# A change to a kernel

A Trainium2 kernel in raw Bass. Each change is traced through the code before it is run; then its result is given, and at the end why.

## The inputs

From the reference program:

~~~python
D_MODEL = 2048
BATCH = 1
SEQ = 256
DEPTH = 1
CHUNK = 64
EPS = 1e-6
S5_GROUPS = 32
S5_GROUP_DIM = 16
S5_WIDTH = S5_GROUPS * S5_GROUP_DIM
S5_STATE = 64
S5_DT_MIN = 1e-3
S5_DT_MAX = 1e-1
HG_HEADS = 6
HG_DK = 128
HG_DV = 128
HG_KEY_WIDTH = HG_HEADS * HG_DK
HG_WIDTH = HG_HEADS * HG_DV
ML_HEADS = 4
ML_DH = 192
ML_WIDTH = ML_HEADS * ML_DH
ML_CONV = 4
MIX_WIDTH = S5_WIDTH + HG_WIDTH + ML_WIDTH
N_BRANCH = 3
FFN_DIM = 5632
FFN_CONV = 3
IN_WIDTHS = (S5_WIDTH,
             HG_KEY_WIDTH, HG_KEY_WIDTH,
             HG_WIDTH, HG_WIDTH,
             ML_WIDTH, ML_WIDTH, ML_WIDTH,
             ML_HEADS, ML_HEADS,
             N_BRANCH * D_MODEL)
IN_TOTAL = 12040
_first_inputs = first_inputs
_narrow_inputs = first_inputs
MLA_HEADS = 8
Q_LORA = 512
KV_LORA = 512
QK_NOPE = 128
QK_ROPE = 64
V_DIM = 128
ROPE_THETA = 10000.0
Q_BLOCK = 128
DIL_HEADS = 8
DIL_DIM = 128
DIL_PATTERNS = ((128, 1), (512, 4), (2048, 16))
DIL_BLOCK = 64
N_BRANCH_2 = 2
def setup_inputs(seed=0):
    out = dict(first_inputs(seed))
    for name, value in second_inputs(seed + 1).items():
        if name != "x":
            out[name + "_2"] = value
    return out
def setup_inputs(seed=0):
    import zlib
    import numpy as np
    out = dict(_drawn_inputs(seed))
    spreads = {}
    factors = {'g_mix_2': 8.0,
     'b_gate_2': 8.0,
     'g_cq_2': 8.0,
     'w_uq_2': 8.0,
     'g_ckv_2': 8.0,
     'w_ukv_2': 6.286,
     'g_q_nope_2': 8.0,
     'g_q_rope_2': 8.0,
     'g_k_nope_2': 8.0,
     'g_k_rope_2': 8.0,
     'g_q_dil_2': 64.0,
     'g_k_dil_2': 64.0,
     'w_o_mla_2': 6.285,
     'g_ffn_2': 29.765}
    for name, (base, spread) in spreads.items():
        noise = np.random.default_rng([zlib.crc32(name.encode()), seed]).standard_normal(out[name].shape)
        drawn = base * np.exp(spread * noise) if base else spread * noise
        out[name] = __import__('jax').numpy.asarray(drawn.astype(out[name].dtype))
    for name, factor in factors.items():
        out[name] = (out[name] * factor).astype(out[name].dtype)
    return out
~~~

## The kernel

This version passes the check below. Parts that the changes do not touch are left out, as marked.

~~~python
from contextlib import ExitStack
import numpy as np
import concourse.bass as bass
from concourse import mybir
F32 = mybir.dt.float32
R32 = mybir.dt.float32r
I32 = mybir.dt.int32
ALU = mybir.AluOpType
ACT = mybir.ActivationFunctionType
AX = mybir.AxisListType
P = 128
T = 256
TB = T // P
D = 2048
KT = D // P
EPS = 1e-6
RING = 4
UNIT = KT * P
AHEAD = 2
# ... lines 20 to 33 left out
SPLIT_UP = 34
# ... lines 35 to 61 left out
GATES, HALF = 48, UNIT // 2
# ... lines 63 to 67 left out
def gate_tile(c):
    for first, last, at in ((0, 20, 62), (20, 38, 28), (38, 46, 82), (46, 48, 90)):
        if first <= c < last:
            return at + c - first
GATE_TILE = {gate_of(c): gate_tile(c) for c in range(GATES)}
# ... lines 73 to 76 left out
        self.sem, self.base, self.i, self.per, self.k = sem, 0, None, 0, 0
    def add(self, n=1):
        self.k += n
    def value(self):
        if self.i is None or self.per == 0:
            return self.base + self.k
        return self.i * self.per + (self.base + self.k)
# ... lines 84 to 91 left out
        self.landed, self.rounded, self.lowered, self.consumed, self.drained = (
            [Count(s) for s in sems] for sems in (landed, rounded, lowered, consumed, drained))
    def next(self, drained=True, split=False):
# ... lines 95 to 97 left out
        before, free = self.consumed[s].value(), self.drained[s].value()
# ... lines 99 to 115 left out
    def skip(self, n, drained=True, split=False):
# ... lines 117 to 131 left out
def build(nc, t, out):
    with ExitStack() as ctx:
        def sb(name, shape, dt=F32):
            return ctx.enter_context(nc.sbuf_tensor(name, shape, dt))
        def alias(name, base, shape, at=0, more=0):
            return nc.alloc_sbuf_tensor_at(name, shape, R32, offset=base + at * T * 4 + more)
        ring = sb("ring", [P, RING, UNIT])
        ring_base = nc.sbuf_base - RING * UNIT * 4
        xT = sb("xT", [P, KT, T])
        hT = sb("hT", [P, KT, T])
        hT_base = nc.sbuf_base - KT * T * 4
        vec = sb("vec", [P, VCOLS])
        cst = sb("cst", [P, 3, P])
        pick = sb("pick", [P, 3, 2 * HEADS - 1])
        w_if = sb("w_if", [P, KT, 32 + ML])
        ones = sb("ones", [P, P])
        acol = sb("acol", [P, TB, ML])
        lb = sb("lb", [P, 4, HG])
        s5c = sb("s5c", [P, 16, S5_STATES])
        s5p = sb("s5p", [P, S5_STEPS, 2, S5_STATES])
        small = sb("small", [P, 2, 8])
        xms = sb("xms", [P, T])
        xrs = sb("xrs", [P, T])
        xtmp = sb("xtmp", [P, T])
        sb("arena_pad", [P, -nc.sbuf_base % 128 // 4])
        ARENA = nc.sbuf_bytes_remaining // 4 // 16 * 16
        arena = sb("arena", [P, ARENA])
        arena_base = nc.sbuf_base - ARENA * 4
        def tiles(at, n):
            assert at + n * T <= ARENA, (at + n * T, ARENA)
            return arena[:, at:at + n * T].rearrange("p (k t) -> p k t", t=T)
        w_low = alias("w_low", ring_base, [P, RING, UNIT])
        w_high = alias("w_high", arena_base, [P, RING, UNIT], 94, W_SHIFT)
        mix_high, mix_low = (alias(f"mix_{n}", arena_base, [P, KT, T], a) for n, a in (("high", 46), ("low", 62)))
        in2_early = alias("in2_early", hT_base, [P, 8, 2, T])
        in2_mid = alias("in2_mid", arena_base, [P, 3, 2, T], 88)
        in2_next = alias("in2_next", arena_base, [P, 1, 2, T], 127)
        in2_late = alias("in2_late", arena_base, [P, KT - LATE, 2, T], 0)
        in2 = [part[:, k] for part, n in ((in2_early, 8), (in2_mid, 3), (in2_next, 1), (in2_late, KT - LATE))
               for k in range(n)]
        in2_high, in2_low = [x[:, 0] for x in in2], [x[:, 1] for x in in2]
        out_both = alias("out_both", arena_base, [P, 2, KT, T], 46)
# ... lines 174 to 180 stand in the diff
        y2_all, y2_band = alias("y2_all", arena_base, [P, HEADS, T], 0), alias("y2_band", arena_base, [P, HEADS, T], 26)
        y2_low = alias("y2_low", arena_base, [P, 26, T], 0)
        up_early, up_late = alias("up_early", hT_base, [P, 8, 2, T]), alias("up_late", arena_base, [P, 8, 2, T], 78)
        ups = [part[:, k] for part in (up_early, up_late) for k in range(8)]
        acts_both = alias("acts_both", arena_base, [P, 2, FF_TILES, T], 0)
        acts_low, acts_high = acts_both[:, 0], acts_both[:, 1]
        MT = tiles(0, M_TILES)
        VN = arena[:, 34 * T:46 * T].rearrange("p (b h c) -> p b h c", b=TB, c=P)
        W = 94 * T
        CONV, CA, QH, KH = tiles(78 * T, 6), MT[:, CX0:CX0 + 6], tiles(W + 6 * T, 6), tiles(W + 12 * T, 6)
        rows = arena[0:ML, W + 18 * T:W + 24 * T].rearrange("p (k t) -> p k t", t=T)
        MB, TH = tiles(W + 24 * T, 4), tiles(W + 28 * T, 4)
        PM = arena[:, W:W + 6 * T].rearrange("p (h c) -> p h c", h=ML)
        HH, MSQ = CA, QH
        HK, HPR, HX1 = tiles(W, 6), tiles(W + 6 * T, 6), tiles(W + 12 * T, 6)
        HX0, HF, HQ = MT[:, CX0:CX0 + 6], MT[:, F0:F0 + 6], MT[:, Q0:Q0 + 6]
        PD = tiles(W + 18 * T, 6)
        PO = arena[:, W + 24 * T:W + 27 * T].rearrange("p (h c) -> p h c", h=HG)
        hmask = arena[:, W + 33 * T:W + 37 * T].bitcast(I32).rearrange("p (l c) -> p l c", l=8)
        HO, HSQ = HX1, HX0
        SR, SI = tiles(W, 4), tiles(W + 4 * T, 4)
        turns = [(tiles(82 * T, 4), tiles(86 * T, 4))] + [(tiles(W + 16 * T, 4), tiles(W + 20 * T, 4))] * 3
        tmp_r, tmp_i = tiles(W + 24 * T, 4), tiles(W + 28 * T, 4)
        GA = tiles(W + 33 * T, 4)
        s5_b, s5_c = arena[:, 12 * T:16 * T], arena[:, W + 12 * T:W + 16 * T]
        c_re, c_im, c_new, c_tmp = (arena[:, a * T:(a + 2) * T].rearrange("p (n c) -> p n c", c=S5_ROWS)
                                    for a in (106, 108, 102, 104))
        powers = arena[:, 90 * T:94 * T].rearrange("p (j n a) -> p j n a", j=4, a=S5_SIDE)
        ACTS = tiles(0, FF_TILES)
        cv = tiles(127 * T, 4)
        sum2, square2 = arena[:, 129 * T:130 * T], arena[:, 130 * T:131 * T]
        final_rs, mix2_rs = arena[:, 42 * T:43 * T], arena[:, 43 * T:44 * T]
        in2_rs = arena[:, 44 * T:45 * T]
        P2 = tiles(8 * T, 26)
        VD = arena[:, 34 * T:42 * T].rearrange("p (b h c) -> p b h c", b=TB, c=P)
# ... lines 216 to 218 left out
        VM = arena[:, 86 * T:94 * T].rearrange("p (b h c) -> p b h c", b=TB, c=P)
# ... lines 220 to 228 left out
        bank = [ctx.enter_context(nc.psum_tensor(f"bank{i}", [P, 2, T], F32)) for i in range(4)]
# ... lines 230 to 232 left out
        def sem(name):
            return ctx.enter_context(nc.semaphore(name))
# ... lines 235 to 237 left out
        consumed = [sem(f"unit_consumed{s}") for s in range(RING)]
        drained = [sem(f"bank_drained{s}") for s in range(RING)]
        x_landed = [sem(f"x_landed{g}") for g in range(4)]
        gain_landed, vec_landed, cst_landed = sem("mix_norm_landed"), sem("vec_landed"), sem("cst_landed")
        start_rounded, start_lowered = sem("start_rounded"), sem("start_lowered")
        start_squared, start_summed = sem("start_squared"), sem("start_squares_summed")
        factor_turned, mix_done, h_normed = sem("token_factor_turned"), sem("mix_function_done"), sem("h_normalised")
        hmask_landed, band_landed, x_stored = sem("hmask_landed"), sem("band_landed"), sem("x_stored")
        ones_set = sem("ones_set")
        dve_chain, act_chain = sem("dve_chain"), sem("act_chain")
        norm_squared, norm_summed = sem("norm_squared"), sem("norm_summed")
        norm_mean, norm_rooted, norm_done = sem("norm_mean"), sem("norm_rooted"), sem("norm_done")
        norm_rows, norm_spread = sem("norm_rows_ready"), sem("norm_rows_spread")
        conv_ready, conv_act, qk_ready = sem("ml_conv_ready"), sem("ml_conv_act"), sem("ml_qk_ready")
        if_summed, rows_abs, rows_log, rows_ready, rows_thr = (sem("ml_if_summed"), sem("ml_rows_abs"),
                                                               sem("ml_rows_log"), sem("ml_rows_ready"),
                                                               sem("ml_rows_threshold"))
        cast_done, cast_taken = sem("ml_broadcast_done"), sem("ml_broadcast_taken")
        ml_scored, ml_arg, ml_exp, ml_p = sem("ml_scored"), sem("ml_arg"), sem("ml_exp"), sem("ml_p")
        ml_den_taken = sem("ml_den_taken")
        ml_den, ml_rden, ml_num, ml_h = sem("ml_den"), sem("ml_rden"), sem("ml_num"), sem("ml_h")
        ml_done = sem("ml_done")
        hg_x, hg_scored, hg_taken, hg_out, hg_kept = (sem("hg_x"), sem("hg_scored"), sem("hg_taken"),
                                                      sem("hg_out"), sem("hg_kept"))
        hg_done = sem("hg_done")
        lb_arg, lb_exp = sem("hg_bound_arg"), sem("hg_bound_exp")
        s5_arg, s5_fn = sem("s5_arg"), sem("s5_function")
        s5_fed, s5_in, s5_states = sem("s5_fed"), sem("s5_input_turned"), sem("s5_states")
        s5_c_made = sem("s5_output_matrix_made")
        s5_pre, s5_gelu = sem("s5_pre"), sem("s5_gelu")
        s5_gate, s5_done = sem("s5_gate"), sem("s5_done")
        s5_b_landed, s5_c_landed, s5_out = sem("s5_b_landed"), sem("s5_c_landed"), sem("s5_out")
        h_rounded, h_lowered = sem("h_rounded"), sem("h_lowered")
        half_landed = [sem(f"half_landed{s}") for s in range(RING)]
        half_rounded = [sem(f"half_rounded{s}") for s in range(RING)]
        half_lowered = [sem(f"half_lowered{s}") for s in range(RING)]
# ... lines 274 to 279 stand in the diff
        y_rounded, y_lowered = sem("y_rounded"), sem("y_lowered")
        y2_rounded, y2_lowered = sem("y2_rounded"), sem("y2_lowered")
        raw_rounded, raw_lowered = sem("raw_rounded"), sem("raw_lowered")
        raw_squared, raw_summed = sem("raw_squared"), sem("raw_squares_summed")
        acts_rounded, acts_lowered = sem("acts_rounded"), sem("acts_lowered")
        last_acts_lowered = sem("last_acts_lowered")
        down_drained = [sem(f"down_drained{b}") for b in range(2)]
        at_scored, at_max, at_exp, at_p = sem("at_scored"), sem("at_max"), sem("at_exp"), sem("at_p")
        at_turned, at_pt, at_out, at_kept = sem("at_turned"), sem("at_pt"), sem("at_out"), sem("at_kept")
        at_bias = sem("at_bias")
        in2_made, gate2_summed, gate2_done = sem("in2_made"), sem("gate2_summed"), sem("gate2_done")
        key_turned = sem("key_rope_turned")
        block = ctx.enter_context(nc.Block())
# ... lines 293 to 298 stand in the diff
            return pick[:, part, HEADS - 1 - h:2 * HEADS - 1 - h]
        def each_tile(sq, n):
            return [[(picked(k), sq[:, k])] for k in range(n)]
        blk32, ident, causal = cst[:, 0], cst[:, 1], cst[:, 2]
        def spread(h, n):
            return ident[0:n, h:h + 1].broadcast_to([n, P])
        squares = [xrs, xtmp]
        X_NORM = dict(src=xT, ms=xms, rs=xrs, groups=[None], n=D)
        NORMS = [
            X_NORM,
            dict(src=HH, sq=MSQ, rows=ML, n=ML_DH, groups=[
                [(picked(h, 1 + a // 64 if b - a < P else 0), MSQ[:, k]) for k, a, b, _ in PIECES[h]]
                for h in range(ML)]),
            dict(src=HO, sq=HSQ, rows=HG, groups=each_tile(HSQ, HG), n=P),
            X_NORM,
            X_NORM,
            X_NORM,
            dict(src=CQ, sq=SQE[:, 0:4], ms=MSE, rs=RSE, groups=all_tiles(SQE[:, 0:4], 4), n=512),
            dict(src=CKV, sq=SQE[:, 4:8], ms=MSE, rs=RSE, groups=all_tiles(SQE[:, 4:8], 4), n=512),
            dict(src=QD, sq=SQE, rows=HEADS, groups=each_tile(SQE, HEADS), n=P),
            dict(src=KD, sq=SQE, rows=HEADS, groups=each_tile(SQE, HEADS), n=P),
            dict(src=KR, sq=SQE[:, 0:2], ms=MSE, rs=RSE, n=64,
                 groups=[[(blk32, SQE[:, 0]), (blk32, SQE[:, 1])]]),
            dict(src=QR, sq=RS[:, 4:8], ms=MS[:, 0:2], rs=RS[:, 0:2], n=64,
                 groups=[[(blk32, RS[:, 4 + g]), (blk32, RS[:, 6 + g])] for g in range(2)]),
            dict(src=QN, sq=SQ, rows=HEADS, groups=each_tile(SQ, HEADS), n=P),
            dict(src=KN, sq=SQ, rows=HEADS, groups=each_tile(SQ, HEADS), n=P),
            X_NORM,
        ]
        N_CQ, N_CKV, N_QD, N_KD, N_KR, N_QR, N_QN, N_KN = range(6, 14)
        SCORES, TURNED, OUTPUT = [2, 3, 0], 6, 7
        def latent_banks(j):
            return 0 if j % 2 == 0 else 2
        @block.sync
        def _(sp):
# ... lines 334 to 365 left out
            halves = Units(half_landed, half_rounded, half_lowered, half_consumed, drained)
            def load_half(src, cols=HALF, after=None):
                s, _, before, _, _ = halves.next(False)
# ... lines 369 to 374 left out
            def load_gate(c):
                m, n = gate_of(c)
                for half in range(2):
                    load_half(t["w_gates"][KT * m + n][:, half * HALF:(half + 1) * HALF])
            for part in range(2):
                for half in range(2):
                    c = slice(half * 4 * ML_DH, (half + 1) * 4 * ML_DH)
# ... lines 382 to 390 left out
            for c in range(21, GATES - 1):
                load_gate(c)
            free = [c.value() for c in halves.consumed]
            load_gate(GATES - 1)
            free[2:] = [c.value() for c in halves.consumed[2:]]
            for half in range(2):
                load_half(t["w_glu"][0][:, half * HALF:(half + 1) * HALF])
            glu = [c.value() for c in halves.consumed[0:2]]
# ... lines 399 to 436 left out
        def _(pe):
# ... lines 438 to 442 left out
            def mm(o, lhsT, rhs, first=True, last=True):
                return nc.tensor.matmul(o, lhsT, rhs, start=first, stop=last)
# ... lines 445 to 607 left out
            for j in range(1, RING):
                unit_split(project_split(mix_highs, mix_lows, at=RING))
                if j == 2:
                    norm[0] += 1
                    pe.wait_ge(ones_set, 1)
                    pe.wait_ge(start_summed, 1)
                    for k in range(4):
                        last = mm(bank[RING][:, 1], ones[:], hT[:, k], k == 0, k == 3)
                    last.then_inc(norm_summed, 1)
            for j in range(RING):
                unit_split(project_split(mix_highs, mix_lows), bank_used=False)
            unit_split(project_split(mix_highs, mix_lows))
            pe.wait_ge(cst_landed, 48)
            pe.wait_ge(norm_done, 1)
            turn_factor(xrs)
            unit_split(project_split(mix_highs, mix_lows))
            for g in range(3):
                tokens(g % 2 == 1, mix_highs, mix_lows)
            rounds_split(6, project_split(mix_highs, mix_lows))
            pe.wait_ge(h_normed, KT)
            for k in range(KT):
                last = mm(bank[7][0:32 + ML, 0], w_if[:, k], hT[:, k], k == 0, k == KT - 1)
            last.then_inc(if_summed, 1)
            halves = Units(half_landed, half_rounded, half_lowered, half_consumed, drained)
            halves.drained = units.drained
            def take_half():
                s, there, _, _, _ = halves.next(False)
                pe.wait_ge(half_landed[s], there)
                return s
            def gate():
                at = (halves.pos + 1) % RING
                free = halves.drained[at].value()
                if free > 0:
                    pe.wait_ge(drained[at], free)
                for half in range(2):
                    s, _, _, _, _ = halves.next(half == 1, True)
# ... lines 644 to 651 stand in the diff
                        last = mm(bank[at][:, 0], half_low[:, s, c], h_high[:, k], False, k == KT - 1)
                    last.then_inc(half_consumed[s], 1)
            pe.wait_ge(conv_act, 1)
            for part in range(2):
                if part:
                    pe.wait_ge(qk_ready, 1)
                for h in range(ML):
                    if h % 2 == 0:
                        s = take_half()
                    for o, q0, q1, e in PIECES[h]:
                        for n, (k, _, _, _) in enumerate(PIECES[h]):
                            c = (2 * (h % 2) + n) * ML_DH + e
                            last = mm(bank[4 + o // 2][q0:q1, o % 2], half_raw[:, s, c:c + q1 - q0], CA[:, k],
                                      n == 0, n == 1)
                    if h % 2:
                        last.then_inc(half_consumed[s], 1)
            pe.wait_ge(h_lowered, RING)
            gate()
            pe.wait_ge(rows_ready, 1)
            pe.wait_ge(qk_ready, 2)
            for b in range(TB):
                mm(bank[4][:, 0, b * ML:(b + 1) * ML], rows[:, 2, b * P:(b + 1) * P], ident[0:ML, 0:ML])
            for h in range(ML):
                last = mm(bank[5 + h // 2][:, h % 2], spread(h, ML), rows[:, 3])
            last.then_inc(cast_done, 1)
            gate()
            pe.wait_ge(rows_thr, 1)
            pe.wait_ge(cast_taken, 1)
            for h in range(ML):
                last = mm(bank[5 + h // 2][:, h % 2], spread(h, ML), rows[:, 5])
            last.then_inc(cast_done, 1)
            gate()
            pe.wait_ge(cast_taken, 2)
            for h in range(ML):
                for b in range(TB):
                    for n, (k, p0, p1, _) in enumerate(PIECES[h]):
# ... lines 688 to 773 left out
            for c in range(GATES_FED, GATES):
# ... lines 775 to 959 left out
        def _(act):
# ... lines 961 to 985 left out
            def round_weights(cols):
                s, there, _, _, _ = ahead.next(False, split=True)
                act.wait_ge(landed[s], there)
                A(w_high[:, s, 0:cols], ring[:, s, 0:cols], ACT.Copy).then_inc(rounded[s], 1)
# ... lines 990 to 995 left out
            def tokens(dst, g, split, factor=None, first=False):
# ... lines 997 to 1003 left out
                for b in range(TB):
                    A(dst[:, b, 4 * g:4 * g + 4].rearrange("p h c -> p (h c)"), bank_row[banks[b]],
                      ACT.Copy, scale=1.0 if factor is None else factor[:, b, 0:1]).then_inc(drained[banks[b]], 1)
            def round_merged(n, high, whole):
                s, _, _, _, free = units.next()
                act.wait_ge(drained[s], free + 1)
                A(high[:, n], whole[:, n], ACT.Copy).then_inc(merged_rounded, 1)
            def merge(high, whole, split):
                if not split:
                    ahead.skip(units.pos + KT - ahead.pos, False)
                for n in range(KT):
                    if split or n >= KT - AHEAD:
# ... lines 1016 to 1024 left out
            def round_raw(gain):
                norm[0] += 1
                def high(n):
                    s, _, _, _, free = units.next()
                    act.wait_ge(drained[s], free + 1)
                    A(ups[n][:, 0], xT[:, n], ACT.Copy, scale=v(gain, n)).then_inc(raw_rounded, 1)
# ... lines 1031 to 1038 left out
            def round_down_raw():
                def high(n):
                    A(in2_high[n], xT[:, n], ACT.Copy, scale=s5c[:, 0, n:n + 1]).then_inc(raw_rounded, 1)
                act.wait_ge(gains_made, 1)
                for n in range(KT):
                    for q in range(4):
                        s, _, _, there, _ = units.next(False)
                        round_weights(DOWN * P if 4 * n + q + AHEAD < 4 * KT else UNIT)
# ... lines 1047 to 1078 left out
            for g in range(4):
                act.wait_ge(x_landed[g], 16)
                for k in range(4 * g, 4 * g + 4):
                    A(mix_high[:, k], xT[:, k], ACT.Copy, scale=v("mix_norm", k)).then_inc(start_rounded, 1)
# ... lines 1083 to 1092 left out
            for j in range(10):
                while ahead.pos <= j + AHEAD:
# ... lines 1095 to 1101 left out
                    act.wait_ge(s5_arg, 1)
                    A(s5c[:, 7], s5c[:, 1], ACT.Exp)
                    act.wait_ge(lb_arg, 1)
                    A(lb[:, 1], lb[:, 0], ACT.Exp).then_inc(lb_exp, 1)
                if j == 9:
                    A(s5c[:, 8], s5c[:, 4], ACT.Sin)
                    A(s5c[:, 9], s5c[:, 6], ACT.Sin).then_inc(s5_fn, 1)
            act.wait_ge(factor_turned, 1)
            link(A(acol[:], bank[RING + 1][:, 1, 0:TB * ML].rearrange("p (b h) -> p b h", h=ML), ACT.Copy))
            for g in range(3):
                tokens(VN, g, True, acol)
            def apply(n, function):
                s, _, _, _, free = units.next()
                act.wait_ge(drained[s], free + 1)
                A(MT[:, n], MT[:, n], function).then_inc(mix_done, 1)
            def applied(at, n, function):
                with act.Fori(0, n) as i:
                    units.enter(i)
                    ahead.enter(i, drained=0, split=1)
                    for j in range(RING):
                        round_weights(UNIT)
                        apply(bass.ds(i * RING + (at + j), 1), function)
                units.leave(n)
                ahead.leave(n)
            applied(F0, 3, ACT.Sigmoid)
            applied(Q0, 2, ACT.Silu)
            for j in range(RING):
                if j < AHEAD:
                    round_weights(UNIT)
                apply(Q0 + 2 * RING + j, ACT.Silu)
            halves = Units(half_landed, half_rounded, half_lowered, half_consumed, drained)
            halves.drained = units.drained
            halves_ahead = Units(half_landed, half_rounded, half_lowered, half_consumed, drained)
            halves_ahead.skip(4, False)
            def gate(c):
# ... lines 1137 to 1144 stand in the diff
                    act.wait_ge(half_landed[s], there)
                    A(half_high[:, s], half_raw[:, s], ACT.Copy).then_inc(half_rounded[s], 1)
            act.wait_ge(conv_ready, 1)
            A(CA, CONV, ACT.Silu).then_inc(conv_act, 1)
            act.wait_ge(h_normed, KT)
            for q in range(RING):
                A(h_high[:, 4 * q:4 * q + 4], hT[:, 4 * q:4 * q + 4], ACT.Copy).then_inc(h_rounded, 1)
            act.wait_ge(rows_abs, 1)
            link(A(rows[:, 0], rows[:, 0], ACT.Exp, scale=-1.0))
            A(rows[:, 0], rows[:, 0], ACT.Ln, bias=1.0).then_inc(rows_log, 1)
            for n, (dst, scale) in enumerate(((QH, 1.0), (KH, ML_DH ** -0.5))):
                halves.next(False)
                s, _, _, there, _ = halves.next(False)
                act.wait_ge(half_consumed[s], there)
                for j in range(3):
                    last = A(dst[:, 2 * j:2 * j + 2], bank[4 + j][:], ACT.Copy, scale=scale)
                last.then_inc(qk_ready, 1)
                if n:
                    act.wait_ge(rows_ready, 1)
                    A(rows[:, 5], rows[:, 4], ACT.Exp, scale=-1.0).then_inc(rows_thr, 1)
                round_gate()
            gate(0)
            act.wait_ge(cast_done, 1)
            A(acol[:], bank[4][:, 0, 0:TB * ML].rearrange("p (b h) -> p b h", h=ML), ACT.Copy)
            for j in range(2):
                last = A(MB[:, 2 * j:2 * j + 2], bank[5 + j][:], ACT.Copy)
            last.then_inc(cast_taken, 1)
            round_gate()
            gate(1)
            act.wait_ge(cast_done, 2)
            for j in range(2):
                last = A(TH[:, 2 * j:2 * j + 2], bank[5 + j][:], ACT.Copy)
            last.then_inc(cast_taken, 1)
            for h in range(ML):
                act.wait_ge(ml_arg, h + 1)
# ... lines 1180 to 1183 left out
            round_gate()
            act.wait_ge(ml_h, 1)
            square()
            gate(5)
            root()
            for c in (6, 7):
                round_gate()
                gate(c)
            for c in range(8, 16):
                round_gate()
                gate(c)
            act.wait_ge(hg_out, 1)
            for j in range(3):
                last = A(HO[:, 2 * j:2 * j + 2], bank[4 + j][:], ACT.Copy)
            link(last)
            square()
            round_gate()
            gate(16)
            root()
            for c in (17, 18):
                round_gate()
                gate(c)
            for c in range(19, GATES_FED):
                round_gate()
                gate(c)
            act.wait_ge(s5_out, S5_TILES)
            act.wait_ge(norm_done, 3)
            for m, at in enumerate((Q0, O0)):
                A(y_high[:, 6 * m:6 * m + 6], MT[:, at:at + 6], ACT.Copy).then_inc(y_rounded, 1)
            round_gate()
            gate(GATES_FED)
            act.wait_ge(s5_pre, S5_TILES)
            A(GA, GA, ACT.Gelu_apprx_tanh).then_inc(s5_gelu, 1)
            for c in range(GATES_FED + 1, GATES - 1):
                round_gate()
# ... lines 1219 to 1224 stand in the diff
            for f in range(S5_TILES):
                last = A(MT[:, U0 + f], bank[4 + f // 2][:, f % 2], ACT.Sigmoid, bias=v("b_glu", f))
            last.then_inc(s5_gate, 1)
            round_weights(UNIT)
            act.wait_ge(s5_done, 1)
            A(u_high[:], MT[:, U0:U0 + S5_TILES], ACT.Copy).then_inc(y_rounded, 1)
            merge(out_high, out_sum, True)
            round_raw("ffn_norm")
            acts, convs = Count(ff_done), Count(conv_made)
            def round_act(n):
                A(acts_high[:, bass.ds(n, 1)], ACTS[:, bass.ds(n, 1)], ACT.Copy).then_inc(acts_rounded, 1)
            def copy_half():
                p = (units.pos - 1) % RING
                act.wait_ge(drained[p], units.drained[p].value())
                s, _, _, there, _ = units.next()
                act.wait_ge(consumed[s], there)
                A(xms[:], bank[s][:, 1], ACT.Copy).then_inc(half_copied, 1)
            def pair_round(i, cols, late, first=False):
                for j in range(2):
                    round_weights(cols[2 * j])
                    if first and j == 0:
                        root()
                        act.wait_ge(norm_done, norm[0])
                    copy_half()
                    if late[j]:
                        act.wait_ge(ff_done, acts.value())
                        round_act(i * 2 + j - 1)
                    round_weights(cols[2 * j + 1])
                    convs.add()
                    act.wait_ge(conv_made, convs.value())
                    A(cv[:, 2 * j], cv[:, 2 * j], ACT.Silu).then_inc(silu_pair, 1)
                    copy_half()
                    acts.add()
            def pair_rounds(first, n, late):
                with act.Fori(0, n) as i:
# ... lines 1260 to 1268 left out
            def feed_forward():
                half = SPLIT_UP // 2
                pair_round(0, [UNIT] * RING, (False, True), first=True)
                pair_rounds(1, half - 1, (True, True))
                pair_round(half, [UNIT] * RING, (True, False))
                pair_rounds(half + 1, 20 - half, (False, False))
# ... lines 1275 to 1277 left out
                A(acts_high[:, SPLIT_UP:last], ACTS[:, SPLIT_UP:last], ACT.Copy).then_inc(acts_rounded, 1)
                act.wait_ge(ff_done, acts.value())
                A(acts_high[:, last:], ACTS[:, last:], ACT.Copy).then_inc(acts_rounded, 1)
# ... lines 1281 to 1291 left out
            for u in range(IN2 + GATES2):
# ... lines 1293 to 1295 left out
                if u == 14:
                    act.wait_ge(factor_turned, 2)
                    link(A(acol[:], bank[RING + 1][:, 1, 0:TB * ML].rearrange("p (b h) -> p b h", h=ML), ACT.Copy))
# ... lines 1299 to 1306 left out
                A(G2[:, g], G2[:, g], ACT.Sigmoid, bias=v("b_gate", g)).then_inc(gate2_done, 1)
# ... lines 1308 to 1322 left out
            def latent_drain(j, dst):
                s, _, _, there, _ = units.next()
                act.wait_ge(consumed[s], there)
                for half in range(2):
                    last = A(dst[half], bank[latent_banks(j) + half][:], ACT.Copy)
                last.then_inc(drained[s], 1)
            def four(x, j):
                return [x[:, 4 * j + 2 * half:4 * j + 2 * half + 2] for half in range(2)]
# ... lines 1331 to 1352 left out
            def slope(d):
                A(BS[d % 2], band[:, 0:2], ACT.Copy, scale=SLOPES[d]).then_inc(at_bias, 1)
# ... lines 1355 to 1368 left out
            def keep(i):
# ... lines 1370 to 1372 left out
                A(high[:, h % HEADS], bank[OUTPUT][:, 0], ACT.Copy).then_inc(y2_rounded, 1)
                A(whole[:, h % HEADS], bank[OUTPUT][:, 0], ACT.Copy).then_inc(at_kept, 1)
# ... lines 1375 to 1381 left out
            for i in range(2 * HEADS):
# ... lines 1383 to 1389 left out
                A(PS[i % 2], bank[TURNED][:], ACT.Copy).then_inc(at_pt, 1)
# ... lines 1391 to 1400 left out
        def _(dve):
# ... lines 1402 to 1412 left out
            def tt(o, a, b, op=M):
                return V.tensor_tensor(o, a, b, op)
# ... lines 1415 to 1575 left out
            def empty(u):
                s, _, _, there, _ = units.next()
                dve.wait_ge(consumed[s], there)
                n = u if u < 10 else u - 12
                tt(MT[:, n], bank[s + RING if u < RING else s][:, 0], xrs[:]).then_inc(drained[s], 1)
            MIX = 46
            for u in range(MIX):
                while ahead.pos < min(MIX, max(u + AHEAD + 1, u // 2 + 6)):
                    lower_weights(UNIT)
                if u < 10 or u >= 22:
                    empty(u)
                if u == 9:
                    drained_all()
                    units.skip_tokens(3)
                if u == 2:
                    dve.wait_ge(vec_landed, 16)
                    s5_angles()
                if u == 3:
                    s5_angles_shifted()
                if u == 10:
                    hg_bounds()
                if u == 11:
                    s5_first_power()
                if 12 <= u < 20:
                    s5_power(u - 11) if u - 11 < S5_STEPS else s5_input_factors()
                if 20 <= u < 20 + ML_TILES:
                    last = ml_conv(u - 20)
                    if u == 19 + ML_TILES:
                        last.then_inc(conv_ready, 1)
                if 20 + ML_TILES <= u < 28 + ML_TILES:
                    s5_table((u - 20 - ML_TILES) // 4, (u - 20 - ML_TILES) % 4)
                if u >= MIX - KT:
                    k = u - (MIX - KT)
                    stt(hT[:, k], xT[:, k], v("mix_norm", k), xrs[:]).then_inc(h_normed, 1)
            drained_all()
# ... lines 1611 to 1621 stand in the diff
            stt(rows[:, 0], rows[:, 3], -1.0, rows[:, 3], M, MAX).then_inc(rows_abs, 1)
            link(V.tensor_scalar(rows[:, 3], rows[:, 3], 0.0, None, MIN))
            for q in range(RING):
                k = slice(4 * q, 4 * q + 4)
                dve.wait_ge(h_rounded, q + 1)
                tt(h_low[:, k], hT[:, k], h_high[:, k].bitcast(F32), SUB).then_inc(h_lowered, 1)
            dve.wait_ge(rows_log, 1)
            link(tt(rows[:, 3], rows[:, 3], rows[:, 0], SUB))
            link(V.memset(rows[:, 4], 1.0))
            link(V.tensor_tensor_scan(rows[:, 1], rows[:, 4], rows[:, 3], 0.0, M, ADD))
            link(tt(rows[:, 2], rows[:, 2], rows[:, 1], SUB))
            link(V.tensor_tensor_scan(rows[:, 3], rows[:, 2], rows[:, 2], 0.0, MAX, MAX))
            tt(rows[:, 4], rows[:, 1], rows[:, 3], ADD).then_inc(rows_ready, 1)
            lower_gate()
            lower_gate()
            dve.wait_ge(qk_ready, 2)
            dve.wait_ge(cast_taken, 1)
            for h in range(ML):
                V.tensor_scalar(PM[:, h, 0:T], MB[:, h], acol[:, 0, h:h + 1], 0.0, SUB, MAX)
                V.tensor_scalar(PM[:, h, T:], MB[:, h, P:], acol[:, 1, h:h + 1], 0.0, SUB, MAX).then_inc(ml_arg, 1)
            lower_gate()
            def s5_turn(f, part):
                four = slice(4 * f, 4 * f + 4)
                size = [P, 4, S5_SIDE, S5_SIDE]
                lo_c, lo_s = (powers[:, j, four].rearrange("p n (o a) -> p n o a", o=1).broadcast_to(size)
                              for j in (0, 1))
                hi_c, hi_s = (powers[:, j, four].rearrange("p n (a o) -> p n a o", o=1).broadcast_to(size)
                              for j in (2, 3))
                c4, s4, t4 = (x.rearrange("p n (a b) -> p n a b", b=S5_SIDE) for x in (*turns[f], tiles((4 if f else 74) * T, 4)))
                if part == 0:
                    link(tt(c4, hi_c, lo_c))
                    link(tt(t4, hi_s, lo_s))
                    link(tt(c4, c4, t4, SUB))
                else:
                    link(tt(s4, hi_c, lo_s))
# ... lines 1657 to 1690 left out
            def halves(ap, B):
                return ap.rearrange("p k t -> p (k t)").rearrange("p (n two b) -> p n two b", two=2, b=B)
            def meet(lvl):
                B = 1 << (lvl - 1)
# ... lines 1695 to 1697 left out
                x, q, k, pf, pr = (halves(a, B) for a in (X, HQ, HK, HF, HPR))
# ... lines 1699 to 1768 left out
                    s5_turn(f, 0)
                    lower_gate()
                    s5_turn(f, 1)
                    lower_gate()
                    dve.wait_ge(s5_out, f)
                dve.wait_ge(s5_fed, f + 1)
                tt(tmp_r, turn_s, late[:, :, 0])
                tt(SR, turn_c, late[:, :, 0])
                tt(tmp_i, turn_s, late[:, :, 1])
                tt(SI, turn_c, late[:, :, 1]).then_inc(s5_in, 1)
                dve.wait_ge(s5_in, f + 1)
                lower_gate()
                link(tt(SR, SR, tmp_i, ADD))
                link(tt(SI, SI, tmp_r, SUB))
                if f == 0:
                    s5_output_matrix(0)
                else:
                    s5_kept(f - 1)
                lower_gate()
                for n in range(4):
                    m = mag[:, 4 * f + n:4 * f + n + 1].broadcast_to([P, T])
                    V.tensor_tensor_scan(tmp_r[:, n], m, SR[:, n], 0.0, M, ADD)
                    last = V.tensor_tensor_scan(tmp_i[:, n], m, SI[:, n], 0.0, M, ADD)
                    if n == 1:
                        lower_gate()
                link(last)
                lower_gate()
                link(tt(SR, turn_c, tmp_r))
                link(tt(SI, turn_s, tmp_r))
                link(tt(tmp_r, turn_s, tmp_i))
                tt(tmp_i, turn_c, tmp_i).then_inc(s5_states, 1)
                dve.wait_ge(s5_states, f + 1)
                if f == 0:
                    s5_output_matrix(1)
                lower_gate()
            for c in range(GATES_FED, GATES):
# ... lines 1805 to 1810 stand in the diff
                    .then_inc(y_lowered, 1)
            for c in range(GATES):
                units.drained[2 * c % RING + 1].add()
            lower_weights(UNIT)
            dve.wait_ge(s5_gate, 1)
            tt(MT[:, U0:U0 + 4], MT[:, U0:U0 + 4], GA).then_inc(s5_done, 1)
            lower_weights(UNIT)
            dve.wait_ge(y_rounded, 3)
            tt(y_low[:, U0:U0 + S5_TILES], MT[:, U0:U0 + S5_TILES], u_high[:].bitcast(F32), SUB).then_inc(y_lowered, 1)
            merges = [0]
            def merge(pair, third, high, low, split):
                base = merges[0]
                merges[0] += 1
                if not split:
                    ahead.skip(units.pos + KT - ahead.pos, False)
                def lower_merged(n):
                    dve.wait_ge(merged_rounded, KT * base + n + 1)
                    tt(low[:, n], out_sum[:, n], high[:, n].bitcast(F32), SUB).then_inc(merged_lowered, 1)
                for n in range(KT):
                    s, _, _, there, free = units.next()
                    if split or n >= KT - AHEAD:
                        lower_weights(UNIT)
                    if n > 1:
                        lower_merged(n - 2)
                    if n == KT - 1:
                        lower_merged(n - 1)
                    dve.wait_ge(consumed[s], there)
                    two = pair(n)
                    gated = tt(two, two, bank[s][:])
                    if third:
                        gated.then_inc(dve_chain, 1)
                        chain.add()
                        gated = tt(third(n), third(n), bank[RING + s][:, 0])
                    link(gated)
                    last = tt(out_sum[:, n], two[:, 0], two[:, 1], ADD)
# ... lines 1846 to 1893 left out
            def down_raw():
                def low(n):
                    lower_raw(n, in2_high[n], in2_low[n], s5c[:, 0, n:n + 1])
                for n in range(KT):
                    b = n % 2
                    for q in range(4):
                        s, _, _, there, _ = units.next(False)
                        lower_weights(DOWN * P if 4 * n + q + AHEAD < 4 * KT else UNIT)
# ... lines 1902 to 1912 left out
            def down(after):
# ... lines 1914 to 1932 left out
                turn(7, [DOWN * P] * 6 + [after] * AHEAD)
# ... lines 1934 to 1936 left out
            def gate_third(n):
                at = GATE_TILE[2, n]
                return arena[:, at * T:(at + 1) * T]
# ... lines 1940 to 1944 left out
            halves = Count(half_copied)
            def convolved(n, half, o, s):
# ... lines 1947 to 1949 left out
                halves.add()
                dve.wait_ge(half_copied, halves.value())
# ... lines 1952 to 1957 left out
                made_half(last, half)
            def made_half(last, half):
                if half == 0:
# ... lines 1961 to 1965 left out
            def scaled(n, half, o, s):
                halves.add()
                dve.wait_ge(half_copied, halves.value())
                tt(o, bank[s][:, 0], xms[:], ADD).then_inc(drained[s], 1)
                dve.wait_ge(drained[s], units.drained[s].value())
                made_half(tt(o, o, xrs[:]), half)
            def pair_round(i, cols, made, first=False):
                for j in range(2):
                    for half in range(2):
                        s, _, _, there, _ = units.next()
                        lower_weights(cols[2 * j + half])
                        if first and 2 * j + half == 0:
                            raw_root()
                        dve.wait_ge(consumed[s], there)
                        made(i * RING + (2 * j + half), half, cv[:, 2 * j + half], s)
# ... lines 1981 to 1984 left out
            def feed_forward(made, links):
                acts.add(SPLIT_UP)
                pair_round(0, [UNIT] * RING, made, first=True)
                with dve.Fori(0, 20) as i:
# ... lines 1989 to 1992 left out
                    halves.enter(i, RING)
# ... lines 1994 to 1999 left out
                halves.leave(20)
# ... lines 2001 to 2079 left out
            def key_step():
                root = root_step()
                for half in range(2):
                    last = stt(KR[:, half], KR[:, half], v("g_k_rope", half), root[:, 0])
# ... lines 2084 to 2090 left out
            def lower_ahead(u):
                while ahead.pos - base < min(SPLIT2, u + AHEAD + 1):
# ... lines 2093 to 2140 left out
            for half in range(2):
                for g in range(2):
                    k = 2 * half + g
                    last = stt(QR[:, k], QR[:, k], v("g_q_rope", half), root[:, g])
# ... lines 2145 to 2246 left out
def host_layout(g):
    a = {}
    w = g["w_in"][0]
    at = np.cumsum([0, 512, 768, 768, 768, 768, 768, 768, 768, 4, 4])
# ... lines 2251 to 2338 left out
    for lvl in range(1, 8):
        B = 1 << (lvl - 1)
# ... lines 2341 to 2356 left out
~~~

## The check

Each version is built for the chip and then run in the instruction-level simulator with its race detector on. The run must end, and the outputs must be finite and agree with the reference within bounds. A version can fail by a data race, a semaphore race, a deadlock, NaN or inf, wrong values, a read of memory that it has not written, or a refusal by the build. The simulator fills memory that was never written with NaN and refuses most reads of bytes that still belong to an earlier tile. The race detector takes semaphore waits and drains, with what follows from them, as order. Queue order serves between TensorE's matmuls and transposes, except in the row-tile case below; on another engine it does not order a compute instruction's write after an earlier compute instruction's read, whatever the distance. It also counts as data races, when nothing orders them, two engines on one PSUM bank and 32-partition quadrant, reads included; two matmuls from different row tiles of one tiling mode into one bank and quadrant; and two Pool instructions in which different Q7 cores both read or both write the same 16 partitions, the cores being counted from each operand's start partition. A wait on an engine's compute instruction covers its earlier compute instructions. Most reads of SBUF or PSUM bytes last written under another tensor's name are refused, padding included.

## Change 1, to the kernel above

~~~diff
--- before.py
+++ after.py
@@ -174,7 +174,9 @@
         out_high, out_low = out_both[:, 0], out_both[:, 1]
         y_high, y_low = alias("y_high", arena_base, [P, 12, T], 4), alias("y_low", arena_base, [P, M_TILES, T], 0)
         u_high = alias("u_high", arena_base, [P, S5_TILES, T], 127)
-        h_high, h_low = alias("h_high", arena_base, [P, KT, T], 46), alias("h_low", hT_base, [P, KT, T])
+        h_apart = (arena_base - hT_base) // 4 + 46 * T
+        h_both = alias("h_both", hT_base, [P, 2 * h_apart])[:].rearrange("p (a d) -> p a d", a=2)[:, :, 0:KT * T]
+        h_low, h_high = (h_both[:, a].rearrange("p (k t) -> p k t", t=T) for a in range(2))
         half_raw = ring[:, 0:2].rearrange("p s (q c) -> p (s q) c", c=HALF)
         half_low = alias("half_low", ring_base, [P, RING, HALF])
         half_high = alias("half_high", ring_base, [P, RING, HALF], 2 * UNIT // T)
@@ -274,6 +276,7 @@
         half_consumed = [sem(f"half_consumed{s}") for s in range(RING)]
         silu_pair, ff_done, conv_made = sem("silu_pair"), sem("ff_act_done"), sem("ff_conv_made")
         half_copied = sem("ff_low_half_copied")
+        gate_copied = sem("gate_low_half_copied")
         x_normed, gains_made = sem("x_normalised"), sem("mix2_gains_made")
         raw_squared2, raw_summed2 = sem("raw_squared_with_gain"), sem("raw_squares_with_gain_summed")
         merged_rounded, merged_lowered = sem("merged_rounded"), sem("merged_lowered")
@@ -293,6 +296,9 @@
         def v(name, n=0, rows_=P):
             c = VAT[name] + n
             return vec[0:rows_, c:c + 1]
+        def gate_at(c):
+            at = gate_tile(c)
+            return arena[:, at * T:(at + 1) * T]
         def all_tiles(sq, n):
             return [[(ones[:], sq[:, k]) for k in range(n)]]
         def picked(h, part=0):
@@ -644,8 +650,7 @@
                     pe.wait_ge(half_rounded[s], halves.rounded[s].value())
                     for j in range(KT // 2):
                         k, c = KT // 2 * half + j, slice(j * P, (j + 1) * P)
-                        mm(bank[at][:, 0], half_high[:, s, c], h_high[:, k], k == 0, False)
-                        mm(bank[at][:, 0], half_high[:, s, c], h_low[:, k], False, False)
+                        mm(bank[at][:], half_high[:, s, c], h_both[:, :, k * T:(k + 1) * T], k == 0, False)
                     pe.wait_ge(half_lowered[s], halves.lowered[s].value())
                     for j in range(KT // 2):
                         k, c = KT // 2 * half + j, slice(j * P, (j + 1) * P)
@@ -1137,8 +1142,15 @@
                 halves.next(False, True)
                 s, _, _, there, _ = halves.next(True, True)
                 act.wait_ge(half_consumed[s], there)
-                at = gate_tile(c)
-                A(arena[:, at * T:(at + 1) * T], bank[s][:, 0], ACT.Sigmoid).then_inc(drained[s], 1)
+                A(gate_at(c), bank[s][:, 0], ACT.Copy).then_inc(gate_copied, 1)
+                if c:
+                    gate_sigmoid(c - 1)
+                waiting[c] = (s, halves.drained[s].value())
+            waiting = {}
+            def gate_sigmoid(c):
+                s, there = waiting[c]
+                act.wait_ge(drained[s], there)
+                A(gate_at(c), gate_at(c), ACT.Sigmoid)
             def round_gate():
                 for half in range(2):
                     s, there, _, _, _ = halves_ahead.next(False, split=True)
@@ -1219,6 +1231,7 @@
                 gate(c)
             round_weights(UNIT)
             gate(GATES - 1)
+            gate_sigmoid(GATES - 1)
             halves.next(False)
             s, _, _, there, _ = halves.next(False)
             act.wait_ge(half_consumed[s], there)
@@ -1611,11 +1624,19 @@
             dve.wait_ge(mix_done, 24)
             half_units = Units(half_landed, half_rounded, half_lowered, half_consumed, drained)
             half_units.skip(4, False)
+            gates = [0]
+            def sum_gate(c):
+                at = (2 * c + 1) % RING
+                dve.wait_ge(gate_copied, c + 1)
+                tt(gate_at(c), bank[at][:, 1], gate_at(c), ADD).then_inc(drained[at], 1)
             def lower_gate():
                 for half in range(2):
                     s, _, _, _, _ = half_units.next(False, split=True)
+                    if half and gates[0] >= AHEAD:
+                        sum_gate(gates[0] - AHEAD)
                     dve.wait_ge(half_rounded[s], half_units.rounded[s].value())
                     tt(half_low[:, s], half_raw[:, s], half_high[:, s].bitcast(F32), SUB).then_inc(half_lowered[s], 1)
+                gates[0] += 1
             dve.wait_ge(if_summed, 1)
             link(V.tensor_scalar(rows[:, 2], bank[7][0:ML, 0], v("b_ig", 0, ML), None, ADD))
             link(V.tensor_scalar(rows[:, 3], bank[7][32:32 + ML, 0], v("b_fg", 0, ML), None, ADD))
@@ -1805,6 +1826,8 @@
                 lower_gate()
                 if c == GATES_FED + 1:
                     s5_kept(S5_TILES - 1)
+            for c in range(GATES - AHEAD, GATES):
+                sum_gate(c)
             for m, at in enumerate((Q0, O0)):
                 dve.wait_ge(y_rounded, m + 1)
                 tt(y_low[:, at:at + 6], MT[:, at:at + 6], y_high[:, 6 * m:6 * m + 6].bitcast(F32), SUB)\
~~~

### Trace

1. The hunks in order.
 - Aliases: `h_high` and `h_low` become two views of one tensor `h_both`, based at `hT_base`, with a stride of `h_apart` elements.
 - Semaphores: `gate_copied` is new.
 - Helper: `gate_at(c)` is the arena tile of gate c.
 - PE `gate`: two matmuls on `bank[at][:, 0]` become one over `bank[at][:]` with `h_both[:, :, k * T:(k + 1) * T]`.
 - ACT `gate`: the Sigmoid from PSUM becomes a Copy with `gate_copied`, and a `gate_sigmoid` in place one gate later. The last one follows `gate(GATES - 1)`.
 - DVE: `sum_gate` adds `bank[at][:, 1]` and now increments `drained[at]`. It is called in `lower_gate` two gates late and twice at the end.

2. Addresses. View a=0 begins at `hT_base`. View a=1 begins `h_apart * 4` bytes later, which is arena_base + 46*T*4, the old `h_high` place. The unpacking `h_low, h_high` takes a=0 first, so low stays on hT and high at tile 46. The end of the declared tensor is arena_base + (arena_base - hT_base) + 92 tiles. The gap is hT (16 tiles of 1 KiB) plus small tensors. The arena holds at least 131 tiles, as `hmask` ends at W + 37T, and ring and xT take 48 KiB. Out of about 208 KiB usable, the gap is therefore at most about 29 tiles, and the end lies near tile 121, inside the arena. The stride is at most about (29+46)*256 = 19,200 elements, below the 32,768 which the Trainium skill (SBUF) gives as failing in a step field. Closed.

3. Names. Does a read meet bytes written under another name? ACT writes `h_high` and DVE writes `h_low`, both now through `h_both`, and PE reads `h_both` and `h_high`, the same tensor. DVE's `tt(h_low[:, k], hT[:, k], ...)` reads hT before it overwrites it in place. PE's `w_if` reads of hT end with `if_summed`, which DVE waits on first. PE's `pe.wait_ge(h_lowered, RING)` precedes the first gate, and each lowering waited on its `h_rounded`, so all 32 runs are written. Closed by that wait.

4. PE arithmetic. The moving operand is [P, 2, 256] = 512 columns and the output is 512 fp32, one 2 KiB bank. Column half 0 receives W_high·h_low and half 1 W_high·h_high. The low loop then adds W_low·h_high to half 0 with start False. At k=0 (half 0, j=0) start clears the whole bank and the same instruction writes both halves. No other start comes until the next gate in that bank. Bank half 1 has no stop flag; the skill (PSUM) states that `last_mm` has no observable effect on hardware. The sum of both halves is the former three-term result.

5. Banks. Four `take_half` calls precede (h=0 and 2, two parts), so pos=4 and `at` = 5%4 = 1 for gate 0, then 3, then 1. DVE's `at = (2 * c + 1) % RING` gives 1, 3, 1; gate 47 gives 95%4 = 3. ACT's s is the second half of each pair, also 1 or 3. These agree.

6. Ordering inside one gate. ACT waits `half_consumed[s]`, incremented by the last low matmul, so all matmuls of that gate are covered. ACT reads half 0 and increments `gate_copied`. DVE waits `gate_copied` ≥ c+1, reads half 1 of the same bank, and increments `drained[at]`. PE waits `drained[at]` before gate c+2. So ACT, DVE and PE touch that bank one after another. The DVE operand pair is one PSUM and one SBUF input, which is legal. `gate_copied` is raised by ACT alone, in gate order.

7. The values of `drained`. In `apply`, `free + 1` is waited on after `units.next()`, so the count after `next` includes the present drain. `waiting[c]` stores `halves.drained[s].value()` after `next(True, True)`, the count with gate c's drain in it. Only `sum_gate(c)` can bring the semaphore there: the next increment on that bank is gate c+2's. The total per bank is unchanged, 24 each, as `units.drained[2*c%RING+1].add()` counts. Closed.

8. Does ACT wait on DVE while DVE waits on ACT? `gate(c)` runs `gate_sigmoid(c-1)`, which needs `sum_gate(c-1)`, issued in `lower_gate` number c+1 after its first half. That half needs `half_rounded` of gate c+1. First trips on ACT: two `round_gate` calls in the QH/KH loop (gates 0, 1), `gate(0)` without sigmoid, `cast_taken`, `round_gate` (2), `gate(1)`. DVE: lowers 0 and 1, waits `qk_ready` 2 and `cast_taken` 1, fills `PM`, then lower 2, where `sum_gate(0)` needs `gate_copied` 1. Every item is issued before ACT stops in `gate(1)`, so it proceeds. PE's gate 2 needs drain 0, in lower 2 itself, which precedes the half PE needs anyway.

9. Middle and last trips. For c=20 ACT has rounded 21 before `gate(20)`, so lower 21 can run its first half and then `sum_gate(19)`. At GATES_FED = F, ACT's `gate(F)` needs lower F+1, and `s5_kept(S5_TILES - 1)` comes after that lower, so `s5_pre` is no obstacle. End: `gate(46)` needs lower 47, whose halves are rounded just before. `gate(47)` needs `sum_gate(46)`, in DVE's final loop, which waits only on `gate_copied` 47. The final sigmoid needs `sum_gate(47)` and `gate_copied` 48, already raised by the copy. DVE reaches `y_rounded` 3 only later.

10. The new dependency would close a cycle where DVE, between lower c and lower c+1, waits, directly or through PE, for an ACT result issued after `gate(c)`. Candidates are `root()` after `gate(5)` and after `gate(16)`. The DVE lines there (1657 to 1768) are left out, so the place of lowers 6 and 17 against the root's wait is not visible. ACT rounds gates 6 and 17 ahead of those gates, so the weights for the lowers are available. The printed lines show no cycle.

11. Who reads a finished gate tile? `gate_sigmoid` increments nothing. ACT's later `s5_gate` increment follows `gate_sigmoid(GATES - 1)`, and DVE waits `s5_gate` before any merge reads gates. A wait on an engine's compute instruction covers its earlier compute instructions, so all 48 sigmoids are covered. The in-place steps are ordered by `gate_copied` and then `drained`. Tiles 28 to 45, 62 to 81 and 82 to 91 miss `h_high` at 46 to 61.

12. Reuse of the tiles: ACT's Copy writes at the same point as the old Sigmoid, after the same `half_consumed`. The order against earlier users such as `turns[0]` at 82 still comes through DVE's lowering and PE. `waiting` and `gate_sigmoid` are bound before the first call of `gate`. Closed.

13. Weighing: addresses, names, bank turns, counts and hand-offs agree in what is printed. The riskiest new access is DVE's read of `bank[at][:, 1]`, closed by `dve.wait_ge(gate_copied, c + 1)` before it and `drained[at]` after. The remaining doubt is a deadlock around the two roots in left-out lines. The forecast is a pass.

Verdict before the run: it passes the check (chance of passing: 77 in 100).

### Result

The version passed the check. It also gave the right result on a Trainium2 chip.

## Why change 1 passed

A near version read memory that it had not written, or went out of bounds:

~~~text
RuntimeError: Attempt to read data for sbuf tensor h_span_63 (id: 38) accessed memory that's potentially conflicting with
  - h_high_61 (line 137, 
~~~

From that version to this one:

~~~diff
--- before.py
+++ after.py
@@ -175,8 +175,7 @@
         y_high, y_low = alias("y_high", arena_base, [P, 12, T], 4), alias("y_low", arena_base, [P, M_TILES, T], 0)
         u_high = alias("u_high", arena_base, [P, S5_TILES, T], 127)
-        h_high, h_low = alias("h_high", arena_base, [P, KT, T], 46), alias("h_low", hT_base, [P, KT, T])
         h_apart = (arena_base - hT_base) // 4 + 46 * T
-        h_span = alias("h_span", hT_base, [P, 2 * h_apart])
-        h_both = h_span[:].rearrange("p (a d) -> p a d", a=2)[:, ::-1]
+        h_both = alias("h_both", hT_base, [P, 2 * h_apart])[:].rearrange("p (a d) -> p a d", a=2)[:, :, 0:KT * T]
+        h_low, h_high = (h_both[:, a].rearrange("p (k t) -> p k t", t=T) for a in range(2))
         half_raw = ring[:, 0:2].rearrange("p s (q c) -> p (s q) c", c=HALF)
         half_low = alias("half_low", ring_base, [P, RING, HALF])
@@ -1144,5 +1143,5 @@
                 s, _, _, there, _ = halves.next(True, True)
                 act.wait_ge(half_consumed[s], there)
-                A(gate_at(c), bank[s][:, 1], ACT.Copy).then_inc(gate_copied, 1)
+                A(gate_at(c), bank[s][:, 0], ACT.Copy).then_inc(gate_copied, 1)
                 if c:
                     gate_sigmoid(c - 1)
@@ -1630,5 +1629,5 @@
                 at = (2 * c + 1) % RING
                 dve.wait_ge(gate_copied, c + 1)
-                tt(gate_at(c), bank[at][:, 0], gate_at(c), ADD).then_inc(drained[at], 1)
+                tt(gate_at(c), bank[at][:, 1], gate_at(c), ADD).then_inc(drained[at], 1)
             def lower_gate():
                 for half in range(2):
~~~

The decisive rule, from the check and the near version's message, is that most reads of SBUF or PSUM bytes must be made under the tensor name that last wrote them. PE now reads both parts of h in one moving operand, `h_both[:, :, k * T:(k + 1) * T]`. One tensor must therefore span from `hT_base` through tile 61 of the arena, where the high part ends, and ACT and DVE must write through it.

The line that keeps this right is `h_low, h_high = (h_both[:, a].rearrange("p (k t) -> p k t", t=T) for a in range(2))`. ACT's rounding and DVE's subtraction then write under `h_both`, and `pe.wait_ge(h_lowered, RING)` comes before the first gate.

The near version kept `h_high` and `h_low` as separate `alias` tensors and read them through `h_span`, which nothing wrote. Its message names exactly that: a read of `h_span_63` conflicting with `h_high_61`.

The near version's `::-1` made view 0 the high part. That is why its ACT copied `bank[s][:, 1]` and its DVE added `bank[at][:, 0]`. Here low comes first and those halves are exchanged to match. Half 0 still collects W_low·h_high, and the two halves are summed after `gate_copied`, so their order does not affect the result.

The trace in hindsight. The forecast was right. Step 3 decided it: writes and reads of both h parts go through one tensor, the property the near version lacked. Steps 5 to 9 close the new ACT to DVE to PE hand-off.

Recounted: h_apart is at most (29 + 46) × 256 = 19,200 elements, the banks are 1, 3, 1 and 3 for gate 47, there are 24 drains per bank, and `sum_gate(c-1)` sits in lower c+1.

Step 10's list of candidates is too short: ACT runs gates 2 to 4 between `gate(1)` and `gate(5)`, in left-out lines after its loop over the heads, and the trace did not weigh them. Step 10 also rested on left-out lines around the two `root()` calls, and steps 5 and 7 on the partly hidden `Units`. The pass settles the doubt over a deadlock there in the simulator, and the run on the chip gave the right result.

To carry over. When one operand is made to span two buffers that were separate aliases, check that the last writer of every byte it reads also goes through the spanning tensor, because most reads of bytes last written under another name are refused, even at matching addresses.
